# A change to a kernel

A Trainium2 kernel in raw Bass. Each change is traced through the code before it is run; then its result is given, and at the end why.

## The inputs

From the reference program:

~~~python
D_MODEL = 1024
BATCH = 1
SEQ = 512
DEPTH = 2
N_MIXERS = 3
D_FF = 2816
LN_EPS = 1e-5
ALPHA = (2 * DEPTH) ** 0.25
BETA = (8 * DEPTH) ** -0.25
GRID_W = 64
NA_HEADS = 16
NA_HEAD_DIM = D_MODEL // NA_HEADS
NA_ROWS = 8
NA_COLS = 16
NA_QB = 16
HGRN_HEAD_DIM = 128
HGRN_HEADS = D_MODEL // HGRN_HEAD_DIM
HGRN_CHUNK = 64
S5_GROUP_CH = 16
S5_STATE = 64
S5_GROUPS = D_MODEL // S5_GROUP_CH
S5_GROUP_BLOCK = 16
N_NA_LAYERS = (DEPTH + N_MIXERS - 1) // N_MIXERS
N_HGRN_LAYERS = (DEPTH + N_MIXERS - 2) // N_MIXERS
N_S5_LAYERS = (DEPTH + N_MIXERS - 3) // N_MIXERS
kernel_name = 'hybrid_na_hgrn2_s5_macaron_deepnorm_encoder'
_drawn_inputs = setup_inputs
def setup_inputs(seed: int = 0) -> dict:
    key = jax.random.key(seed)
    ks = jax.random.split(key, 24)
    d = D_MODEL
    def nrm(k, shape, s):
        return jax.random.normal(k, shape, jnp.float32) * s
    s5_shape = (N_S5_LAYERS, 2, S5_GROUPS, S5_STATE)
    n_idx = jnp.arange(S5_STATE, dtype=jnp.float32)
    return {
        'x': nrm(ks[0], (BATCH, SEQ, d), 1.0),
        'c': nrm(ks[1], (BATCH, d), 1.0),
        'ada_w': nrm(ks[2], (DEPTH, d, 9 * d), d ** -0.5),
        'ada_b': nrm(ks[3], (DEPTH, 9 * d), 0.01),
        'ln_g': 1.0 + nrm(ks[4], (DEPTH, 3, d), 0.01),
        'ln_b': nrm(ks[5], (DEPTH, 3, d), 0.01),
        'ffn_w_in': nrm(ks[6], (DEPTH, 2, d, 2 * D_FF), d ** -0.5),
        'ffn_w_out': nrm(ks[7], (DEPTH, 2, D_FF, d), BETA * D_FF ** -0.5),
        'na_w_qkv': nrm(ks[8], (N_NA_LAYERS, d, 3 * d), d ** -0.5),
        'na_rpb': nrm(ks[9], (N_NA_LAYERS, NA_HEADS, 2 * NA_ROWS - 1, 2 * NA_COLS - 1), 0.1),
        'na_w_out': nrm(ks[10], (N_NA_LAYERS, d, d), BETA * d ** -0.5),
        'hgrn_w_in': nrm(ks[11], (N_HGRN_LAYERS, d, 5 * d), d ** -0.5),
        'hgrn_lb_logits': nrm(ks[12], (2, DEPTH, d), 0.1),
        'hgrn_norm_g': 1.0 + nrm(ks[13], (N_HGRN_LAYERS, d), 0.01),
        'hgrn_w_out': nrm(ks[14], (N_HGRN_LAYERS, d, d), BETA * d ** -0.5),
        's5_a_re': -0.5 + nrm(ks[15], s5_shape, 0.01),
        's5_a_im': math.pi * n_idx + nrm(ks[16], s5_shape, 0.01),
        's5_log_dt': jax.random.uniform(ks[17], (N_S5_LAYERS, 2, S5_GROUPS), jnp.float32, math.log(1e-3), math.log(1e-1)),
        's5_b_re': nrm(ks[18], (N_S5_LAYERS, S5_GROUPS, S5_STATE, S5_GROUP_CH), (2 * S5_GROUP_CH) ** -0.5),
        's5_b_im': nrm(ks[19], (N_S5_LAYERS, S5_GROUPS, S5_STATE, S5_GROUP_CH), (2 * S5_GROUP_CH) ** -0.5),
        's5_c_re': nrm(ks[20], (N_S5_LAYERS, S5_GROUPS, S5_GROUP_CH, S5_STATE), S5_STATE ** -0.5),
        's5_c_im': nrm(ks[21], (N_S5_LAYERS, S5_GROUPS, S5_GROUP_CH, S5_STATE), S5_STATE ** -0.5),
        's5_d': nrm(ks[22], (N_S5_LAYERS, d), 1.0),
        's5_w_out': nrm(ks[23], (N_S5_LAYERS, d, 2 * d), BETA * d ** -0.5),
    }
def setup_inputs(seed=0):
    import zlib
    import numpy as np
    out = dict(_drawn_inputs(seed))
    spreads = {}
    factors = {'ada_b': 7.337, 'na_rpb': 8.0, 'hgrn_lb_logits': 8.0, 'hgrn_norm_g': 8.0}
    for name, (base, spread) in spreads.items():
        noise = np.random.default_rng([zlib.crc32(name.encode()), seed]).standard_normal(out[name].shape)
        drawn = base * np.exp(spread * noise) if base else spread * noise
        out[name] = jnp.asarray(drawn.astype(out[name].dtype))
    for name, factor in factors.items():
        out[name] = (out[name] * factor).astype(out[name].dtype)
    return out
~~~

## The kernel

This version passes the check below. Parts that the changes do not touch are left out, as marked.

~~~python
from contextlib import ExitStack
import concourse.bass as bass
from concourse import mybir
class Phase:
    def __init__(self, kind, iters, body, kt, ffn=None, layer=None, sub=None, half=None, tile0=0, mixer=None, last=False,
                 per_tile=1, ln=None):
        self.kind, self.iters, self.body, self.kt = kind, iters, body, kt
        self.ffn, self.layer, self.sub, self.half, self.tile0 = ffn, layer, sub, half, tile0
        self.mixer, self.last, self.per_tile, self.ln = mixer, last, per_tile, ln
        self.ada = None
class AdaRide:
    def __init__(self, n, ride0, layer, half0, start=0):
        self.n, self.ride0, self.layer, self.half0, self.start = n, ride0, layer, half0, start
P = 128
# ... lines 15 to 21 left out
T = 512
D = 1024
KT = D // P
# ... lines 25 to 32 left out
NA_HEADS = 16
HD = D // NA_HEADS
# ... lines 35 to 37 left out
KEYS = ROWS * KW
KEY_START = [0, 8, 24, 32]
VARIANT = [0, 1, 1, 2]
SHIFT = [16, 8, 0]
# ... lines 42 to 51 stand in the diff
class Semaphores:
    def __init__(self, sem):
        self.w_hi_done = sem("w_hi_done")
        self.w_lo_done = sem("w_lo_done")
        self.unit_done = sem("unit_done")
# ... lines 57 to 80 left out
        self.h_ready = sem("h_ready")
        self.x_ready = sem("x_ready")
        self.const_done = sem("const_done")
# ... lines 84 to 124 left out
        self.ev_done = sem("ev_done")
        self.qs_done = sem("qs_done")
        self.gs_done = sem("gs_done")
        self.vtok_mm = sem("vtok_mm")
        self.vtok_ready = sem("vtok_ready")
        self.f_done = sem("f_done")
        self.k1_done = sem("k1_done")
        self.lg_done = sem("lg_done")
        self.cum_done = sem("cum_done")
        self.dd_done = sem("dd_done")
        self.e1_done = sem("e1_done")
        self.e2_done = sem("e2_done")
        self.gs1_done = sem("gs1_done")
        self.gs2_done = sem("gs2_done")
# ... lines 139 to 144 stand in the diff
        self.kkt_mm = sem("kkt_mm")
        self.kkt_ready = sem("kkt_ready")
        self.pp_mm = sem("pp_mm")
        self.st_done = sem("st_done")
        self.inter_mm = sem("inter_mm")
        self.osq_done = sem("osq_done")
        self.ms_mm = sem("ms_mm")
        self.lnv_done = sem("lnv_done")
        self.hrstd_done = sem("hrstd_done")
        self.n1_done = sem("n1_done")
        self.n2_done = sem("n2_done")
        self.hhi_done = sem("hhi_done")
        self.ho_ready = sem("ho_ready")
        self.hconst = sem("hconst")
        self.am_zero = sem("am_zero")
# ... lines 160 to 169 left out
        for half, pairs in enumerate(HALF_PAIRS):
# ... lines 171 to 179 left out
    half, ride = [4, 0], 0
# ... lines 181 to 185 left out
    unit = pair = otile = stat = 0
    uses, last_user = [0] * 5, [None] * 5
    for n, ph in enumerate(phases):
        ph.n = n
        ph.u0, ph.p0, ph.y0, ph.t0 = unit, pair, otile, stat
        ph.uses, ph.last_user = list(uses), list(last_user)
# ... lines 192 to 203 left out
def build(nc, x_in, c_in, ada_w, ada_b, ln_g, ln_b, ffn_w_in, ffn_w_out, na_w_qkv, na_rpb, na_w_out,
# ... lines 205 to 207 left out
    with ctx:
        def sb(name, shape, dt=F32, where=ctx):
            return where.enter_context(nc.sbuf_tensor(name, shape, dt))
        sb("lead", [P, 96])
        x = sb("x", [P, KT, T])
        h_hi = sb("h_hi", [P, KT, T], F32R)
        h_lo = sb("h_lo", [P, KT, T], F32R)
# ... lines 215 to 218 left out
        sq = sb("sq", [P, T])
        zsum = sb("zsum", [P, T])
        qsum = sb("qsum", [P, T])
        mean = sb("mean", [P, T])
        tok = sb("tok", [P, 4, T // P])
        h32 = [sb(f"h32_{i}", [P, T]) for i in range(2)]
        ident = sb("ident", [P, P])
        mean_w = sb("mean_w", [P, P])
        head_w = sb("head_w", [P, P])
        one = sb("one", [P, 1])
        eps_col = sb("eps_col", [P, 1])
        vec = sb("vec", [P, 3, P])
        c_silu = sb("c_silu", [P, KT])
        mods = sb("mods", [P, LAYERS, MODS, KT])
        A = sb("A", [P, NLN, KT])
        B = sb("B", [P, NLN, KT])
        M = sb("M", [P, NLN, KT])
        AG = sb("AG", [P, NLN, KT])
        AB = sb("AB", [P, NLN, KT])
        lb = sb("lb", [P, 2, KT])
        lb1 = sb("lb1", [P, 2, KT])
        small = sb("small", [P, 4, 2 * KT])
        sb("gap", [P, 120])
        reg = ExitStack()
# ... lines 243 to 246 left out
        reg = ExitStack()
# ... lines 248 to 255 left out
        reg = ExitStack()
# ... lines 257 to 273 left out
        reg = ExitStack()
        with reg:
            ohg_hi = sb("ohg_hi", [P, KT, T], F32R, where=reg)
            ohg_lo = sb("ohg_lo", [P, KT, T], F32R, where=reg)
# ... lines 278 to 280 left out
            q_raw = sb("q_raw", [P, T], where=reg)
            q_sig = sb("q_sig", [P, T], where=reg)
            v_raw = sb("v_raw", [P, T], where=reg)
# ... lines 284 to 289 stand in the diff
            e1 = [sb(f"e1_{d}", [P, T], where=reg) for d in range(2)]
            am = [sb(f"am{d}", [P, T], where=reg) for d in range(2)]
            st = [sb(f"st{d}", [P, NCH - 1, P], where=reg) for d in range(2)]
            gam = [sb(f"gam{d}", [P, NCH], where=reg) for d in range(2)]
            gam_t = [sb(f"gam_t{d}", [P, NCH], where=reg) for d in range(2)]
            keep = [sb(f"keep{d}", [P, T], BF16, where=reg) for d in range(2)]
# ... lines 296 to 302 stand in the diff
        block = ctx.enter_context(nc.Block())
# ... lines 304 to 310 stand in the diff
        def unit_of(ph, i, s):
            return ph.u0 + ph.body * i + s
        def source(ph, i, s):
            if ph.kind == "in":
                col = (ph.tile0 + s // 2) * P + (F if s % 2 else 0)
                return win[ph.layer, ph.sub, :, :, bass.ds(i * (2 * P) + col, P)]
# ... lines 317 to 323 stand in the diff
            k0 = ph.tile0 + (s % 2) * ph.kt
            return wout[ph.layer, ph.sub, :, k0:k0 + ph.kt, bass.ds(i * (2 * P) + (s // 2) * P, P)]
        def slot_free(eng, sem, ph, i, s):
# ... lines 327 to 329 left out
            else:
                eng.wait_ge(sem, unit_of(ph, i, s) - ph.body + 1)
        def lot(ph, i, s):
# ... lines 333 to 345 stand in the diff
                        convert(nxt, 0, s)
                    if s < ph.body:
                        finish(ph, ph.iters - 1, s)
# ... lines 349 to 434 left out
        def _(act):
# ... lines 436 to 439 left out
            def finish(ph, i, s):
# ... lines 441 to 451 left out
                if ph.kind == "na":
# ... lines 453 to 457 left out
                    if s == 2:
# ... lines 459 to 461 left out
                        for cb in range(CB):
                            k0 = KEY_START[cb]
# ... lines 464 to 483 stand in the diff
            def end(ph, i):
                if ph.kind == "na":
# ... lines 486 to 489 left out
                    for hp in range(2):
                        head = i * 2 + hp
                        act.wait_ge(S.neg_done, head + 1)
                        for cb in range(CB):
                            ins = nc.scalar.activation(p_sb[hp][:, cb], p_sb[hp][:, cb], ACT.Exp,
                                                       bias=p_neg[hp][:, cb:cb + 1], accum_out=p_sum[hp][:, cb:cb + 1])
# ... lines 496 to 525 stand in the diff
                    if n * KT + k >= 2:
                        act.wait_ge(S.h_ready, n * KT + k - 1)
                    nc.scalar.activation(h32[k % 2][:], x[:, k, :], ACT.Identity, bias=B[:, n, k:k + 1], scale=A[:, n, k:k + 1])
                    nc.scalar.activation(h_hi[:, k, :], x[:, k, :], ACT.Identity, bias=B[:, n, k:k + 1],
                                         scale=A[:, n, k:k + 1]).then_inc(S.h_hi_done, 1)
# ... lines 531 to 561 left out
        def _(dve):
# ... lines 563 to 571 left out
            def finish(ph, i, s):
# ... lines 573 to 582 left out
                if ph.kind == "out" and s % ph.per_tile == ph.per_tile - 1:
# ... lines 584 to 593 left out
                    else:
# ... lines 595 to 602 left out
                        nc.vector.tensor_scalar(xo, zt[j % 2][:], 1.0, None, ALU.mult).then_inc(S.x_copied, 1)
                if ph.kind == "na" and s == 1:
                    dve.wait_ge(S.unit_done, unit_of(ph, i, s) + 1)
# ... lines 606 to 611 stand in the diff
                        head = i * 2 + hp
                        dve.wait_ge(S.s_mm, head + 1)
                        dve.wait_ge(S.bias_done, head + 1)
# ... lines 615 to 639 left out
                    dve.wait_ge(S.o_copied, i + 1)
                    nc.vector.tensor_scalar(ona_hi[:, bass.ds(i, 1)], zt[0][:], 1.0, None, ALU.mult).then_inc(S.o_hi_done, 1)
# ... lines 642 to 722 stand in the diff
                if k == 0:
                    if not (isinstance(slot, int) and slot == 0):
# ... lines 725 to 882 left out
        def _(pool):
            nc.gpsimd.memset(ident[:], 0.0).then_inc(S.hconst, 1)
            pool.wait_ge(S.hconst, 1)
            nc.gpsimd.affine_select(out=ident[:], in_=ident[:], compare_op=ALU.not_equal, fill=1.0, base=0,
                                    pattern=[[-1, P]], channel_multiplier=1).then_inc(S.const_done, 1)
            nc.gpsimd.memset(zsum[:], 0.0).then_inc(S.tab_zero, 1)
# ... lines 889 to 894 stand in the diff
                nc.gpsimd.memset(qsum[:], 0.0).then_inc(S.zeroed, 1)
                pool.wait_ge(S.zeroed, 2 * (n + 1))
# ... lines 897 to 934 left out
            def hgrn_constants():
# ... lines 936 to 943 left out
                for d in range(2):
# ... lines 945 to 959 left out
                    nc.gpsimd.tensor_copy(tri[d][:], tri_f[:]).then_inc(S.hconst, 1)
                    done += 1
# ... lines 962 to 979 stand in the diff
            for ph in phases:
                if ph.kind == "na":
                    pool.wait_ge(S.unit_done, ph.u0)
                    make_mask()
                    make_bias(0)
                    with pool.Fori(1, ph.iters) as i:
                        make_bias(i)
# ... lines 987 to 993 stand in the diff
                        restart_sums(0)
                        nc.gpsimd.memset(sq[:], 0.0).then_inc(S.qsum_done, 2)
                        nc.gpsimd.memset(qsum[:], 0.0).then_inc(S.zsum_done, 1)
# ... lines 997 to 1010 left out
        def _(pe):
            def unit(ph, i, s, bank, hi, lo, first, start, stop, ready=None, at0=0, between=None):
                pe.wait_ge(S.w_lo_done, unit_of(ph, i, s) + 1)
                for k in range(ph.kt):
                    if ready is not None:
                        pe.wait_ge(ready[0], ready[1] + k + 1)
                    if between is not None and k == ph.kt - 2:
                        between(ph)
                    a, b = hi[:, at0 + k, :], lo[:, at0 + k, :]
                    nc.tensor.matmul(ps[:, bank, :], w_hi[s][:, k, :], a, start=start and k == 0, stop=False)
                    nc.tensor.matmul(ps[:, bank, :], w_hi[s][:, k, :], b, start=False, stop=False)
                    ins = nc.tensor.matmul(ps[:, bank, :], w_lo[s][:, k, :], a, start=False, stop=stop and k == ph.kt - 1)
                ins.then_inc(S.unit_done, 1)
# ... lines 1024 to 1102 left out
            def values(i, hp):
# ... lines 1104 to 1109 left out
                r = slice(64 * hp, 64 * hp + 64)
                for w in range(CB * 2):
                    cb = w // 2
# ... lines 1113 to 1163 stand in the diff
                        c = slice((ch // 2) * P, (ch // 2 + 1) * P)
# ... lines 1165 to 1189 stand in the diff
                ins = nc.tensor.transpose(ps[:, 6, t * P:t * P + rows], vrow[0:rows, t, :], ident[0:rows, 0:rows])
            ins.then_inc(S.vec_mm, 1)
# ... lines 1192 to 1201 left out
            for ph in phases:
# ... lines 1203 to 1241 left out
                if ph.kind == "na":
                    def proj(i, s):
                        if isinstance(i, int):
                            ready = (S.h_ready, KT) if s == 0 else None
                        else:
                            pe.wait_ge([S.q_ready, S.k_ready, S.v_ready][s], i)
                            ready = None
                        unit(ph, i, s, s, h_hi, h_lo, None, True, True, ready)
                    for s in range(3):
                        proj(0, s)
                    with pe.Fori(1, ph.iters) as i:
                        for s in range(3):
                            proj(i, s)
                            attend(i - 1, s)
# ... lines 1256 to 1277 stand in the diff
                for half in range(2):
                    for k in range(4):
# ... lines 1280 to 1305 left out
~~~

## The check

Each version is built for the chip and then run in the instruction-level simulator with its race detector on. The run must end, and the outputs must be finite and agree with the reference within bounds. A version can fail by a data race, a semaphore race, a deadlock, NaN or inf, wrong values, a read of memory that it has not written, or a refusal by the build. The simulator fills memory that was never written with NaN and refuses most reads of bytes that still belong to an earlier tile. The race detector takes semaphore waits and drains, with what follows from them, as order. Queue order serves between TensorE's matmuls and transposes, except in the row-tile case below; on another engine it does not order a compute instruction's write after an earlier compute instruction's read, whatever the distance. It also counts as data races, when nothing orders them, two engines on one PSUM bank and 32-partition quadrant, reads included; two matmuls from different row tiles of one tiling mode into one bank and quadrant; and two Pool instructions in which different Q7 cores both read or both write the same 16 partitions, the cores being counted from each operand's start partition. A wait on an engine's compute instruction covers its earlier compute instructions. Most reads of SBUF or PSUM bytes last written under another tensor's name are refused, padding included.

## Change 1, to the kernel above

~~~diff
--- before.py
+++ after.py
@@ -42,10 +42,13 @@
 RPB_R, RPB_C = 15, 31
 TAB_C = 64
 HEADS = 8
+HG_COL = [2, 3, 1, 0, 4]
+HG_BANK = [0, 1, 2, 0, 1]
 CH = 64
 NCH = T // CH
 HALF_PAIRS = [12, 10]
 NLN = 6
+PIPELINED = ("hg",)
 DVE_CENTRED = 4
 HM = D // 2
 HT = HM // P
@@ -139,6 +142,7 @@
         self.gam_done = sem("gam_done")
         self.qq_done = sem("qq_done")
         self.kk_done = sem("kk_done")
+        self.early_done = sem("early_done")
         self.qg_done = sem("qg_done")
         self.a_mm = sem("a_mm")
         self.am_ready = sem("am_ready")
@@ -284,6 +288,9 @@
             f_sig = [sb(f"f_sig{d}", [P, T], where=reg) for d in range(2)]
             gt_raw = sb("gt_raw", [P, T], where=reg)
             gt_sig = sb("gt_sig", [P, T], where=reg)
+            gt = sb("gt", [P, T], where=reg)
+            osq = sb("osq", [P, T], where=reg)
+            hold = sb("hold", [P, 2], where=reg)
             kk = [zt[0], zt[1]]
             lg = [sb(f"lg{d}", [P, T], where=reg) for d in range(2)]
             cum = [sb(f"cum{d}", [P, T], where=reg) for d in range(2)]
@@ -296,7 +303,12 @@
             tri = [sb(f"tri{d}", [P, P], U8, where=reg) for d in range(2)]
             tri_f = sb("tri_f", [P, P], where=reg)
             v_tok = h32[0]
-            kk_tok = [f_sig[0], f_sig[1]]
+            on = h32[1]
+            kk_tok = [zsum, qsum]
+            qg = [sq, mean]
+            kk_early = [lg[0], lg[1]]
+            def half_of(tile, d):
+                return tile[:].rearrange("p (c t) -> p c t", t=CH)[:, :, d * (CH // 2):(d + 1) * (CH // 2)]
         table = nc.dram_tensor("bias_rows", [NA_HEADS, RPB_R + 1, TAB_C], F32)
         ps = ctx.enter_context(nc.psum_tensor("ps", [P, 8, 512], F32))
         S = Semaphores(lambda name: ctx.enter_context(nc.semaphore(name)))
@@ -304,7 +316,7 @@
         win = ffn_w_in.rearrange("l s (k p) n -> l s p k n", p=P)
         wqkv = na_w_qkv.rearrange("l (k p) n -> l p k n", p=P)
         wna = na_w_out.rearrange("l (k p) n -> l p k n", p=P)
-        whg = hgrn_w_in.rearrange("l (k p) n -> l p k n", p=P)
+        whg = hgrn_w_in.rearrange("l (k p) (c n) -> l p k c n", p=P, n=D)
         whgo = hgrn_w_out.rearrange("l (k p) n -> l p k n", p=P)
         wout = ffn_w_out.rearrange("l s (k p) n -> l s p k n", p=P)
         ada = ada_w.rearrange("l (k p) n -> l k p n", p=P)
@@ -317,7 +329,7 @@
             if ph.kind == "na":
                 return wqkv[0, :, :, bass.ds(i * P + s * D, P)]
             if ph.kind == "hg":
-                return whg[0, :, :, bass.ds(i * P + s * D, P)]
+                return whg[0, :, :, HG_COL[s], bass.ds(i * P if HG_COL[s] else i * 2 * HD, P)]
             if ph.ffn is None:
                 w = wna if ph.mixer == "na" else whgo
                 return w[0, :, :, bass.ds(i * (4 * P) + s * P, P)]
@@ -333,13 +345,20 @@
             return i * 16 + 16 * (ph.uses[s] + 1)
         def drive(eng, convert, finish, end, after, ride=None):
             for n, ph in enumerate(phases):
-                with eng.Fori(1, ph.iters) as i:
+                def steps(i):
                     for s in range(ph.body):
                         convert(ph, i, s)
                         finish(ph, i - 1, s)
                         if ride is not None and ph.ada is not None:
                             ride(ph, i, s)
                     end(ph, i - 1)
+                first = 1
+                if ph.kind in PIPELINED:
+                    steps(1)
+                    steps(2)
+                    first = 3
+                with eng.Fori(first, ph.iters) as i:
+                    steps(i)
                 nxt = phases[n + 1] if n + 1 < len(phases) else None
                 for s in range(max(ph.body, 4)):
                     if nxt is not None and s < min(nxt.body, 4):
@@ -464,20 +483,74 @@
                             ins = nc.scalar.activation(v_win[:, cb], v[:, :, k0:k0 + KW], ACT.Copy)
                         ins.then_inc(S.v_ready, 1)
                 if ph.kind == "hg":
+                    hgrn_step(ph, i, s)
+            def hgrn_step(ph, i, s):
+                later = not (isinstance(i, int) and i == 0)
+                bank = ps[:, HG_BANK[s], :]
+                if s in (0, 1):
                     act.wait_ge(S.unit_done, unit_of(ph, i, s) + 1)
-                    bank = ps[:, [0, 1, 2, 0, 1][s], :]
-                    if s == 0:
-                        if not (isinstance(i, int) and i == 0):
-                            act.wait_ge(S.ho_ready, i)
-                        nc.scalar.activation(q_raw[:], bank, ACT.Copy)
-                        nc.scalar.activation(q_sig[:], bank, ACT.Sigmoid).then_inc(S.ev_done, 1)
+                    if later:
+                        act.wait_ge(S.k1_done, i * 2 + s - 1)
+                    nc.scalar.activation(f_sig[s][:], bank, ACT.Sigmoid).then_inc(S.ev_done, 1)
+                    if later:
+                        hgrn_keys(i - 1, s)
                     if s == 1:
-                        nc.scalar.activation(v_raw[:], bank, ACT.Copy).then_inc(S.ev_done, 1)
-                    if s in (2, 3):
-                        nc.scalar.activation(f_sig[s - 2][:], bank, ACT.Sigmoid).then_inc(S.ev_done, 1)
-                    if s == 4:
-                        nc.scalar.activation(gt_raw[:], bank, ACT.Copy)
-                        nc.scalar.activation(gt_sig[:], bank, ACT.Sigmoid).then_inc(S.ev_done, 1)
+                        log_f(i, 0)
+                if s == 2:
+                    log_f(i, 1)
+                    act.wait_ge(S.unit_done, unit_of(ph, i, s) + 1)
+                    if later:
+                        act.wait_ge(S.vtok_mm, i)
+                    nc.scalar.activation(v_raw[:], bank, ACT.Copy).then_inc(S.ev_done, 1)
+                    for d in range(2):
+                        n = i * 2 + d
+                        act.wait_ge(S.dd_done, n + 1)
+                        if later:
+                            act.wait_ge(S.qg_done, n - 1)
+                        nc.scalar.activation(e1[d][:], lg[d][:], ACT.Exp).then_inc(S.e1_done, 1)
+                        nc.scalar.activation(lg[d][:], lg[d][:], ACT.Exp, scale=-1.0).then_inc(S.e2_done, 1)
+                if s == 3:
+                    act.wait_ge(S.unit_done, unit_of(ph, i, s) + 1)
+                    if later:
+                        act.wait_ge(S.qq_done, i * 2)
+                        act.wait_ge(S.qs_done, i)
+                        act.wait_ge(S.n1_done, i - 1)
+                    nc.scalar.activation(q_raw[:], bank, ACT.Copy)
+                    nc.scalar.activation(q_sig[:], bank, ACT.Sigmoid).then_inc(S.ev_done, 1)
+                    if later:
+                        square(i - 1)
+                    act.wait_ge(S.vtok_mm, i + 1)
+                    nc.scalar.activation(v_tok[:], ps[:, 3, :], ACT.Copy).then_inc(S.vtok_ready, 1)
+                if s == 4:
+                    act.wait_ge(S.unit_done, unit_of(ph, i, s) + 1)
+                    if later:
+                        act.wait_ge(S.gs_done, i)
+                    nc.scalar.activation(gt_raw[:], bank, ACT.Copy)
+                    nc.scalar.activation(gt_sig[:], bank, ACT.Sigmoid).then_inc(S.ev_done, 1)
+                    for d in range(2):
+                        n = i * 2 + d
+                        act.wait_ge(S.gs2_done, n + 1)
+                        if later:
+                            act.wait_ge(S.st_done, (n - 1) * (NCH - 1))
+                        lo = 1 - d
+                        nc.scalar.activation(gam[d][:, lo:lo + NCH - 1], gam_t[d][:, lo:lo + NCH - 1], ACT.Exp).then_inc(S.gam_done, 1)
+                    if later:
+                        root(i - 1, i + 1)
+            def log_f(i, d):
+                act.wait_ge(S.f_done, i * 2 + d + 1)
+                nc.scalar.activation(lg[d][:], f_sig[d][:], ACT.Ln).then_inc(S.lg_done, 1)
+            def hgrn_keys(j, d):
+                act.wait_ge(S.kkt_mm, j * 2 + d + 1)
+                nc.scalar.activation(kk_tok[d][:], ps[:, 3, :], ACT.Copy).then_inc(S.kkt_ready, 1)
+            def square(j):
+                act.wait_ge(S.inter_mm, j * 2 + 2)
+                nc.scalar.activation(osq[:], ps[:, 7, :], ACT.Square).then_inc(S.osq_done, 1)
+            def root(j, heads_gated):
+                act.wait_ge(S.qs_done, heads_gated)
+                act.wait_ge(S.ms_mm, j + 1)
+                nc.scalar.activation(q_sig[:], ps[:, 3, :], ACT.Ln, bias=eps_col[:]).then_inc(S.lnv_done, 1)
+                act.wait_ge(S.lnv_done, j + 1)
+                nc.scalar.activation(q_sig[:], q_sig[:], ACT.Exp, scale=-0.5).then_inc(S.hrstd_done, 1)
             def wait_heads(i):
                 if not (isinstance(i, int) and i == 0):
                     act.wait_ge(S.s_mm, i * 2)
@@ -496,30 +569,11 @@
                         ins.then_inc(S.exp_done, 1)
                     act.wait_ge(S.pt_mm, i * 2 + 2)
                     nc.scalar.activation(p_key[1][:], ps[:, 5:7, :], ACT.Copy).then_inc(S.pt_ready1, 1)
-                if ph.kind == "hg":
-                    act.wait_ge(S.vtok_mm, i + 1)
-                    nc.scalar.activation(v_tok[:], ps[:, 3, :], ACT.Copy).then_inc(S.vtok_ready, 1)
+                if ph.kind == "hg" and isinstance(i, int) and i == ph.iters - 1:
                     for d in range(2):
-                        n = i * 2 + d
-                        act.wait_ge(S.f_done, n + 1)
-                        nc.scalar.activation(lg[d][:], f_sig[d][:], ACT.Ln).then_inc(S.lg_done, 1)
-                    for d in range(2):
-                        n = i * 2 + d
-                        act.wait_ge(S.dd_done, n + 1)
-                        nc.scalar.activation(e1[d][:], lg[d][:], ACT.Exp).then_inc(S.e1_done, 1)
-                        nc.scalar.activation(lg[d][:], lg[d][:], ACT.Exp, scale=-1.0).then_inc(S.e2_done, 1)
-                        act.wait_ge(S.gs2_done, n + 1)
-                        lo = 1 - d
-                        nc.scalar.activation(gam[d][:, lo:lo + NCH - 1], gam_t[d][:, lo:lo + NCH - 1], ACT.Exp).then_inc(S.gam_done, 1)
-                    for d in range(2):
-                        act.wait_ge(S.kkt_mm, i * 2 + d + 1)
-                        nc.scalar.activation(kk_tok[d][:], ps[:, 3, :], ACT.Copy).then_inc(S.kkt_ready, 1)
-                    act.wait_ge(S.inter_mm, i * 2 + 2)
-                    nc.scalar.activation(v_raw[:], ps[:, 7, :], ACT.Square).then_inc(S.osq_done, 1)
-                    act.wait_ge(S.ms_mm, i + 1)
-                    nc.scalar.activation(q_sig[:], ps[:, 3, :], ACT.Ln, bias=eps_col[:]).then_inc(S.lnv_done, 1)
-                    act.wait_ge(S.lnv_done, i + 1)
-                    nc.scalar.activation(q_sig[:], q_sig[:], ACT.Exp, scale=-0.5).then_inc(S.hrstd_done, 1)
+                        hgrn_keys(i, d)
+                    square(i)
+                    root(i, ph.iters)
             def make_h(n):
                 for k in range(KT):
                     act.wait_ge(S.norm_done, n * KT + k + 1)
@@ -606,6 +660,8 @@
                     if not (isinstance(i, int) and i == 0):
                         dve.wait_ge(S.s_mm, i * 2)
                     nc.vector.tensor_copy(k_sb[:].rearrange("p a b -> p (a b)"), ps[:, 1, :]).then_inc(S.k_ready, 1)
+                if ph.kind == "hg":
+                    hgrn_step(i, s)
             def end(ph, i):
                 if ph.kind == "na":
                     for hp in range(2):
@@ -642,81 +698,109 @@
                     dve.wait_ge(S.o_hi_done, i + 1)
                     nc.vector.tensor_tensor(ona_lo[:, bass.ds(i, 1)], zt[0][:], ona_hi[:, bass.ds(i, 1)].bitcast(F32),
                                             ALU.subtract).then_inc(S.o_ready, 1)
-                if ph.kind == "hg":
-                    hgrn_end(ph, i)
-            def hgrn_end(ph, i):
-                chunked = [lambda a: a.rearrange("p (c t) -> p c t", t=CH)] * 2
-                for d in range(2):
-                    n = i * 2 + d
-                    dve.wait_ge(S.ev_done, i * 5 + 3 + d)
-                    nc.vector.tensor_scalar(f_sig[d][:], f_sig[d][:], lb1[:, d, bass.ds(i, 1)], lb[:, d, bass.ds(i, 1)],
-                                            ALU.mult, ALU.add).then_inc(S.f_done, 1)
-                    dve.wait_ge(S.f_done, n + 1)
-                    nc.vector.tensor_scalar(kk[d][:], f_sig[d][:], -1.0, 1.0, ALU.mult, ALU.add).then_inc(S.k1_done, 1)
-                for d in range(2):
-                    n = i * 2 + d
-                    step = 1 - 2 * d
-                    dve.wait_ge(S.am_zero, 3)
-                    dve.wait_ge(S.lg_done, n + 1)
-                    if not (isinstance(i, int) and i == 0):
-                        dve.wait_ge(S.inter_mm, i * 2)
-                    nc.vector.tensor_tensor_scan(out=cum[d][:, ::step], data0=keep[d][:, ::step], data1=lg[d][:, ::step],
-                                                 initial=0.0, op0=ALU.mult, op1=ALU.add).then_inc(S.cum_done, 1)
-                    dve.wait_ge(S.cum_done, n + 1)
-                    b = cum[d][:].rearrange("p (c t) -> p c t", t=CH)
-                    ref = CH // 2 - d
-                    last = (CH - 1) * (1 - d)
-                    nc.vector.tensor_tensor(lg[d][:].rearrange("p (c t) -> p c t", t=CH), b,
-                                            b[:, :, ref:ref + 1].to_broadcast([P, NCH, CH]), ALU.subtract).then_inc(S.dd_done, 1)
-                    lo = 1 - d
-                    fro = d
-                    nxt = b[:, lo:lo + NCH - 1, ref:ref + 1].rearrange("p a b -> p (a b)")
-                    end_ = b[:, fro:fro + NCH - 1, last:last + 1].rearrange("p a b -> p (a b)")
-                    mine = b[:, fro:fro + NCH - 1, ref:ref + 1].rearrange("p a b -> p (a b)")
-                    g = gam_t[d][:, lo:lo + NCH - 1]
-                    nc.vector.tensor_tensor(g, end_, mine, ALU.subtract).then_inc(S.gs1_done, 1)
-                    dve.wait_ge(S.gs1_done, n + 1)
-                    nc.vector.tensor_tensor(g, g, nxt, ALU.add).then_inc(S.gs2_done, 1)
-                for d in range(2):
-                    n = i * 2 + d
-                    dve.wait_ge(S.e1_done, n + 1)
+                if ph.kind == "hg" and isinstance(i, int) and i == ph.iters - 1:
+                    masked(i, 0)
+                    masked(i, 1)
+                    states(i, 0)
+                    states(i, 1)
+                    normed(i)
+            def hgrn_step(i, s):
+                later = not (isinstance(i, int) and i == 0)
+                if s in (0, 1):
+                    if later:
+                        masked(i - 1, s)
+                    forget(i, s)
+                if s == 1:
+                    decay(i, 0)
+                    if later:
+                        states(i - 1, 0)
+                if s == 2:
+                    decay(i, 1)
+                    if later:
+                        states(i - 1, 1)
+                if s == 3:
+                    for d in range(2):
+                        n = i * 2 + d
+                        dve.wait_ge(S.k1_done, n + 1)
+                        dve.wait_ge(S.e2_done, n + 1)
+                        nc.vector.tensor_tensor(kk[d][:], kk[d][:], lg[d][:], ALU.mult).then_inc(S.kk_done, 1)
+                        dve.wait_ge(S.kk_done, n + 1)
+                        nc.vector.tensor_copy(half_of(kk_early[d], d), half_of(kk[d], d))
+                        nc.vector.memset(half_of(kk_early[d], 1 - d), 0.0).then_inc(S.early_done, 1)
                     dve.wait_ge(S.qs_done, i + 1)
-                    nc.vector.tensor_tensor(e1[d][:], q_raw[:], e1[d][:], ALU.mult).then_inc(S.qq_done, 1)
-                    dve.wait_ge(S.k1_done, n + 1)
-                    dve.wait_ge(S.e2_done, n + 1)
-                    nc.vector.tensor_tensor(kk[d][:], kk[d][:], lg[d][:], ALU.mult).then_inc(S.kk_done, 1)
-                for d in range(2):
-                    n = i * 2 + d
-                    dve.wait_ge(S.am_zero, 3)
-                    dve.wait_ge(S.a_mm, n + 1)
-                    if not (isinstance(i, int) and i == 0):
-                        dve.wait_ge(S.inter_mm, i * 2)
-                    nc.vector.copy_predicated(am[d][:].rearrange("p (a b) -> p a b", b=P),
-                                              tri[d][:].rearrange("p (a b) -> p a b", a=1).to_broadcast([P, T // P, P]),
-                                              ps[:, 4, :].rearrange("p (a b) -> p a b", b=P)).then_inc(S.am_ready, 1)
-                for d in range(2):
-                    n = i * 2 + d
-                    dve.wait_ge(S.pp_mm, n + 1)
-                    dve.wait_ge(S.gam_done, n + 1)
-                    order = list(range(NCH))[::1 - 2 * d]
-                    for m, ch in enumerate(order[:-1]):
-                        new = ps[:, 5 + ch % 2, (ch // 2) * P:(ch // 2 + 1) * P]
-                        if m == 0:
-                            nc.vector.tensor_copy(st[d][:, m], new).then_inc(S.st_done, 1)
-                        else:
-                            dve.wait_ge(S.st_done, n * (NCH - 1) + m)
-                            nc.vector.scalar_tensor_tensor(out=st[d][:, m], in0=st[d][:, m - 1], scalar=gam[d][:, ch:ch + 1],
-                                                           in1=new, op0=ALU.mult, op1=ALU.add).then_inc(S.st_done, 1)
-                dve.wait_ge(S.hrstd_done, i + 1)
-                nc.vector.tensor_tensor(q_raw[:], ps[:, 7, :], q_sig[:], ALU.mult).then_inc(S.n1_done, 1)
-                dve.wait_ge(S.n1_done, i + 1)
-                dve.wait_ge(S.gs_done, i + 1)
-                nc.vector.scalar_tensor_tensor(out=gt_raw[:], in0=q_raw[:], scalar=vec[:, 2, bass.ds(i, 1)], in1=gt_raw[:],
+                    for d in range(2):
+                        n = i * 2 + d
+                        dve.wait_ge(S.e1_done, n + 1)
+                        nc.vector.tensor_tensor(e1[d][:], q_raw[:], e1[d][:], ALU.mult).then_inc(S.qq_done, 1)
+                if s == 4 and later:
+                    normed(i - 1)
+            def forget(i, d):
+                n = i * 2 + d
+                dve.wait_ge(S.ev_done, i * 5 + d + 1)
+                nc.vector.tensor_scalar(f_sig[d][:], f_sig[d][:], lb1[:, d, bass.ds(i, 1)], lb[:, d, bass.ds(i, 1)],
+                                        ALU.mult, ALU.add).then_inc(S.f_done, 1)
+                dve.wait_ge(S.f_done, n + 1)
+                if not (isinstance(i, int) and i == 0):
+                    dve.wait_ge(S.kkt_mm, n - 1)
+                nc.vector.tensor_scalar(kk[d][:], f_sig[d][:], -1.0, 1.0, ALU.mult, ALU.add).then_inc(S.k1_done, 1)
+            def decay(i, d):
+                n = i * 2 + d
+                step = 1 - 2 * d
+                dve.wait_ge(S.am_zero, 3)
+                dve.wait_ge(S.lg_done, n + 1)
+                nc.vector.tensor_tensor_scan(out=cum[d][:, ::step], data0=keep[d][:, ::step], data1=lg[d][:, ::step],
+                                             initial=0.0, op0=ALU.mult, op1=ALU.add).then_inc(S.cum_done, 1)
+                dve.wait_ge(S.cum_done, n + 1)
+                b = cum[d][:].rearrange("p (c t) -> p c t", t=CH)
+                ref = CH // 2 - d
+                last = (CH - 1) * (1 - d)
+                nc.vector.tensor_tensor(lg[d][:].rearrange("p (c t) -> p c t", t=CH), b,
+                                        b[:, :, ref:ref + 1].to_broadcast([P, NCH, CH]), ALU.subtract).then_inc(S.dd_done, 1)
+                lo = 1 - d
+                fro = d
+                nxt = b[:, lo:lo + NCH - 1, ref:ref + 1].rearrange("p a b -> p (a b)")
+                end_ = b[:, fro:fro + NCH - 1, last:last + 1].rearrange("p a b -> p (a b)")
+                mine = b[:, fro:fro + NCH - 1, ref:ref + 1].rearrange("p a b -> p (a b)")
+                g = gam_t[d][:, lo:lo + NCH - 1]
+                if not (isinstance(i, int) and i == 0):
+                    dve.wait_ge(S.gam_done, n - 1)
+                nc.vector.tensor_tensor(g, end_, mine, ALU.subtract).then_inc(S.gs1_done, 1)
+                dve.wait_ge(S.gs1_done, n + 1)
+                nc.vector.tensor_tensor(g, g, nxt, ALU.add).then_inc(S.gs2_done, 1)
+            def masked(j, d):
+                n = j * 2 + d
+                dve.wait_ge(S.am_zero, 3)
+                dve.wait_ge(S.a_mm, n + 1)
+                if not (isinstance(j, int) and j == 0):
+                    dve.wait_ge(S.inter_mm, j * 2)
+                nc.vector.memset(hold[:, d:d + 1], 0.0)
+                nc.vector.copy_predicated(am[d][:].rearrange("p (a b) -> p a b", b=P),
+                                          tri[d][:].rearrange("p (a b) -> p a b", a=1).to_broadcast([P, T // P, P]),
+                                          ps[:, 4, :].rearrange("p (a b) -> p a b", b=P)).then_inc(S.am_ready, 1)
+            def states(j, d):
+                n = j * 2 + d
+                dve.wait_ge(S.pp_mm, n + 1)
+                dve.wait_ge(S.gam_done, n + 1)
+                order = list(range(NCH))[::1 - 2 * d]
+                for m, ch in enumerate(order[:-1]):
+                    new = ps[:, 5 + ch % 2, (ch // 2) * P:(ch // 2 + 1) * P]
+                    if m == 0:
+                        nc.vector.tensor_copy(st[d][:, m], new).then_inc(S.st_done, 1)
+                    else:
+                        dve.wait_ge(S.st_done, n * (NCH - 1) + m)
+                        nc.vector.scalar_tensor_tensor(out=st[d][:, m], in0=st[d][:, m - 1], scalar=gam[d][:, ch:ch + 1],
+                                                       in1=new, op0=ALU.mult, op1=ALU.add).then_inc(S.st_done, 1)
+            def normed(j):
+                dve.wait_ge(S.hrstd_done, j + 1)
+                nc.vector.tensor_tensor(on[:], ps[:, 7, :], q_sig[:], ALU.mult).then_inc(S.n1_done, 1)
+                dve.wait_ge(S.n1_done, j + 1)
+                dve.wait_ge(S.gs_done, j + 1)
+                nc.vector.scalar_tensor_tensor(out=on[:], in0=on[:], scalar=vec[:, 2, bass.ds(j, 1)], in1=gt[:],
                                                op0=ALU.mult, op1=ALU.mult).then_inc(S.n2_done, 1)
-                dve.wait_ge(S.n2_done, i + 1)
-                nc.vector.tensor_scalar(ohg_hi[:, bass.ds(i, 1)], gt_raw[:], 1.0, None, ALU.mult).then_inc(S.hhi_done, 1)
-                dve.wait_ge(S.hhi_done, i + 1)
-                nc.vector.tensor_tensor(ohg_lo[:, bass.ds(i, 1)], gt_raw[:], ohg_hi[:, bass.ds(i, 1)].bitcast(F32),
+                dve.wait_ge(S.n2_done, j + 1)
+                nc.vector.tensor_scalar(ohg_hi[:, bass.ds(j, 1)], on[:], 1.0, None, ALU.mult).then_inc(S.hhi_done, 1)
+                dve.wait_ge(S.hhi_done, j + 1)
+                nc.vector.tensor_tensor(ohg_lo[:, bass.ds(j, 1)], on[:], ohg_hi[:, bass.ds(j, 1)].bitcast(F32),
                                         ALU.subtract).then_inc(S.ho_ready, 1)
             def ada_steps(slot, k, w, width, arrived):
                 dve.wait_ge(*arrived)
@@ -889,6 +973,8 @@
             def restart_sums(n):
                 if n > 0:
                     pool.wait_ge(S.stat_done, 2 * n)
+                    if n == 4:
+                        pool.wait_ge(S.inter_mm, 2 * HEADS)
                 else:
                     pool.wait_ge(S.tab_init, 16)
                 nc.gpsimd.memset(zsum[:], 0.0).then_inc(S.zeroed, 1)
@@ -962,18 +1048,22 @@
                     pool.wait_ge(S.hconst, done)
                 nc.gpsimd.memset(tri_f[:, 0:1], 0.0).then_inc(S.am_zero, 1)
             def gates(i):
-                pool.wait_ge(S.ev_done, i * 5 + 1)
+                later = not (isinstance(i, int) and i == 0)
+                pool.wait_ge(S.ev_done, i * 5 + 4)
                 nc.gpsimd.tensor_tensor(q_raw[:], q_raw[:], q_sig[:], ALU.mult).then_inc(S.qs_done, 1)
                 pool.wait_ge(S.ev_done, i * 5 + 5)
-                nc.gpsimd.tensor_tensor(gt_raw[:], gt_raw[:], gt_sig[:], ALU.mult).then_inc(S.gs_done, 1)
+                if later:
+                    pool.wait_ge(S.n2_done, i)
+                nc.gpsimd.tensor_tensor(gt[:], gt_raw[:], gt_sig[:], ALU.mult).then_inc(S.gs_done, 1)
                 for d in range(2):
                     n = i * 2 + d
                     lo = 1 - d
                     pool.wait_ge(S.qq_done, n + 1)
                     pool.wait_ge(S.gam_done, n + 1)
-                    pool.wait_ge(S.gs2_done, n + 1)
+                    if later:
+                        pool.wait_ge(S.inter_mm, n - 1)
                     part = lambda a: a.rearrange("p (c t) -> p c t", t=CH)[:, lo:lo + NCH - 1]
-                    nc.gpsimd.tensor_tensor(part(cum[d][:]), part(e1[d][:]),
+                    nc.gpsimd.tensor_tensor(part(qg[d][:]), part(e1[d][:]),
                                             gam[d][:, lo:lo + NCH - 1].rearrange("p (a b) -> p a b", b=1).to_broadcast([P, NCH - 1, CH]),
                                             ALU.mult).then_inc(S.qg_done, 1)
             first = True
@@ -987,7 +1077,8 @@
                 if ph.kind == "hg":
                     pool.wait_ge(S.unit_done, ph.u0)
                     hgrn_constants()
-                    with pool.Fori(0, ph.iters) as i:
+                    gates(0)
+                    with pool.Fori(1, ph.iters) as i:
                         gates(i)
                 if ph.kind == "out" and ph.last:
                     if first:
@@ -1113,51 +1204,45 @@
                     ins = nc.tensor.matmul(ps[r, 7, (CB - 1 - cb) * P:(CB - cb) * P], v_key[:, w, r], p_key[hp][:, w, :],
                                            start=w % 2 == 0, stop=w % 2 == 1)
                 ins.then_inc(S.pv_mm, 1)
-            def hgrn(i, part):
-                first = isinstance(i, int) and i == 0
-                if part == 0:
-                    pe.wait_ge(S.ev_done, i * 5 + 2)
-                    if first:
-                        pe.wait_ge(S.const_done, 3)
-                    else:
-                        pe.wait_ge(S.lnv_done, i)
-                    for b in range(T // P):
-                        ins = nc.tensor.transpose(ps[:, 3, b * P:(b + 1) * P], v_raw[:, b * P:(b + 1) * P], ident[:])
-                    ins.then_inc(S.vtok_mm, 1)
-                if part in (1, 2):
-                    d = part - 1
-                    n = i * 2 + d
+            def values_by_token(i):
+                pe.wait_ge(S.ev_done, i * 5 + 3)
+                if not (isinstance(i, int) and i == 0):
+                    pe.wait_ge(S.kkt_ready, i * 2)
+                for b in range(T // P):
+                    ins = nc.tensor.transpose(ps[:, 3, b * P:(b + 1) * P], v_raw[:, b * P:(b + 1) * P], ident[:])
+                ins.then_inc(S.vtok_mm, 1)
+            def hgrn(j, part):
+                first = isinstance(j, int) and j == 0
+                if part in (0, 1):
+                    d = part
+                    n = j * 2 + d
                     pe.wait_ge(S.kk_done, n + 1)
                     pe.wait_ge(S.qq_done, n + 1)
-                    if part == 2 or not first:
+                    if part == 1 or not first:
                         pe.wait_ge(S.am_ready, n)
-                    half = CH // 2
-                    for ch in range(NCH):
-                        key0 = CH * (ch % 2)
-                        col0 = P * (ch // 2)
-                        early, late = (0, half) if d == 0 else (half, 0)
-                        nc.tensor.matmul(ps[key0:key0 + CH, 4, col0 + key0 + late:col0 + key0 + late + half],
-                                         kk[d][:, ch * CH:(ch + 1) * CH], e1[d][:, ch * CH + late:ch * CH + late + half],
-                                         start=True, stop=True)
-                        e = slice(ch * CH + early, ch * CH + early + half)
-                        ins = nc.tensor.matmul(ps[key0 + early:key0 + early + half, 4, e], kk[d][:, e], e1[d][:, e],
-                                               start=True, stop=True)
+                    pe.wait_ge(S.early_done, n + 1)
+                    for part_of, keys_of in ((1 - d, kk[d]), (d, kk_early[d])):
+                        for b in range(T // P):
+                            two = slice(b * P // CH, (b + 1) * P // CH)
+                            a = ps[:, 4, :].rearrange("p (c t) -> p c t", t=CH)[:, two, part_of * (CH // 2):(part_of + 1) * (CH // 2)]
+                            ins = nc.tensor.matmul(a, keys_of[:, b * P:(b + 1) * P], half_of(e1[d], part_of)[:, two, :], start=True, stop=True)
                     ins.then_inc(S.a_mm, 1)
-                    if d == 0:
-                        pe.wait_ge(S.vtok_ready, i + 1)
+                    if d == 1:
+                        pe.wait_ge(S.kkt_ready, n)
+                    elif first:
+                        pe.wait_ge(S.vtok_ready, 1)
                     else:
-                        pe.wait_ge(S.kkt_ready, n)
+                        pe.wait_ge(S.lnv_done, j)
                     for b in range(T // P):
                         c = slice(b * P, (b + 1) * P)
                         ins = nc.tensor.transpose(ps[:, 3, c], kk[d][:, c], ident[:])
                     ins.then_inc(S.kkt_mm, 1)
-                if part in (3, 4):
-                    d = part - 3
-                    n = i * 2 + d
+                if part in (1, 2):
+                    d = part - 1
+                    n = j * 2 + d
+                    pe.wait_ge(S.vtok_ready, j + 1)
                     pe.wait_ge(S.kkt_ready, n + 1)
-                    if d == 1:
-                        pe.wait_ge(S.st_done, n * (NCH - 1))
-                    elif not first:
+                    if d == 1 or not first:
                         pe.wait_ge(S.st_done, n * (NCH - 1))
                     for ch in range(NCH):
                         r = slice(CH * (ch % 2), CH * (ch % 2 + 1))
@@ -1165,25 +1250,28 @@
                         ins = nc.tensor.matmul(ps[:, 5 + ch % 2, (ch // 2) * P:(ch // 2 + 1) * P], kk_tok[d][r, c], v_tok[r, c],
                                                start=True, stop=True)
                     ins.then_inc(S.pp_mm, 1)
-                if part == 4:
+                if part == 3:
+                    if not first:
+                        pe.wait_ge(S.n1_done, j)
                     for d in range(2):
-                        n = i * 2 + d
-                        if d == 0 and not first:
-                            pe.wait_ge(S.n1_done, i)
+                        n = j * 2 + d
                         pe.wait_ge(S.am_ready, n + 1)
                         for b in range(T // P):
                             c = slice(b * P, (b + 1) * P)
                             nc.tensor.matmul(ps[:, 7, c], v_tok[:, c], am[d][:, c], start=d == 0 and b == 0, stop=False,
                                              skip_group_check=True)
+                    for d in range(2):
+                        n = j * 2 + d
                         pe.wait_ge(S.qg_done, n + 1)
                         order = list(range(NCH))[::1 - 2 * d]
                         for m, ch in enumerate(order[1:]):
                             pe.wait_ge(S.st_done, n * (NCH - 1) + m + 1)
-                            ins = nc.tensor.matmul(ps[:, 7, ch * CH:(ch + 1) * CH], st[d][:, m], cum[d][:, ch * CH:(ch + 1) * CH],
+                            ins = nc.tensor.matmul(ps[:, 7, ch * CH:(ch + 1) * CH], st[d][:, m], qg[d][:, ch * CH:(ch + 1) * CH],
                                                    start=False, stop=d == 1 and m == NCH - 2, skip_group_check=True)
                         ins.then_inc(S.inter_mm, 1)
-                    pe.wait_ge(S.osq_done, i + 1)
-                    nc.tensor.matmul(ps[:, 3, :], head_w[:], v_raw[:], start=True, stop=True).then_inc(S.ms_mm, 1)
+                if part == 4:
+                    pe.wait_ge(S.osq_done, j + 1)
+                    nc.tensor.matmul(ps[:, 3, :], head_w[:], osq[:], start=True, stop=True).then_inc(S.ms_mm, 1)
             pe.wait_ge(S.const_done, 3)
             pe.wait_ge(S.small_in, 16 * 7)
             for t, rows in enumerate((120, 120, 48)):
@@ -1256,22 +1344,27 @@
                     for s in range(3):
                         attend(ph.iters - 1, s)
                 if ph.kind == "hg":
-                    banks = [0, 1, 2, 0, 1]
                     def proj(i, s):
                         u = i * 5 + s
-                        if not isinstance(i, int) or s >= 3:
+                        if not (isinstance(i, int) and i == 0) or s >= 3:
                             pe.wait_ge(S.ev_done, u - [1, 1, 4, 2, 2][s])
-                        unit(ph, i, s, banks[s], h_hi, h_lo, None, True, True, (S.h_ready, 4 * KT) if isinstance(i, int) and s == 0 else None)
+                        unit(ph, i, s, HG_BANK[s], h_hi, h_lo, None, True, True,
+                             (S.h_ready, 4 * KT) if isinstance(i, int) and i == 0 and s == 0 else None)
+                    def head(i):
+                        for s in range(5):
+                            proj(i, s)
+                            if s == 4:
+                                pe.wait_ge(S.vtok_ready, i + 1)
+                            hgrn(i - 1, s)
+                            if s == 3:
+                                values_by_token(i)
                     for s in range(5):
                         proj(0, s)
-                    with pe.Fori(1, ph.iters) as i:
-                        for s in range(3):
-                            proj(i, s)
-                            hgrn(i - 1, s)
-                        hgrn(i - 1, 3)
-                        hgrn(i - 1, 4)
-                        proj(i, 3)
-                        proj(i, 4)
+                        if s == 3:
+                            values_by_token(0)
+                    head(1)
+                    with pe.Fori(2, ph.iters) as i:
+                        head(i)
                     for s in range(5):
                         hgrn(ph.iters - 1, s)
             for t in range(T // P):
~~~

### Trace

1. Hunks, in order.
- Constants: `HG_COL`, `HG_BANK`, `PIPELINED`; semaphore `early_done`.
- SBUF: new `gt`, `osq`, `hold`; `on = h32[1]`; `kk_tok = [zsum, qsum]`; `qg = [sq, mean]`; `kk_early = lg`; `half_of`.
- `whg` gains a column-block axis; `source` indexes it.
- `drive` peels trips 1 and 2 for "hg".
- ScalarE: `hgrn_step`, `log_f`, `hgrn_keys`, `square`, `root`; the `end` work remains for the last head.
- VectorE: `hgrn_step`, `forget`, `decay`, `masked`, `states`, `normed`.
- Pool: `restart_sums` waits `inter_mm` at n == 4; `gates` writes `gt` and `qg`, trip 0 peeled.
- TensorE: `values_by_token`, five `hgrn` parts on banks 3 to 7, `head(i)` with trip 1 peeled.

2. Weight columns. Old s = 0..4 read q, v, f0, f1, gate from blocks 0..4. New order is f0, f1, v, q, gate with blocks 2, 3, 1, 0, 4, matching the evacuations. `i * 2 * HD` is i*128 = `i * P`. Same bytes.

3. Banks 0 to 2. `ev_done` rises once per s. Unit (i,3), bank 0, waits u-2 = 5i+1, the f0 read; (i,4) waits 5i+2, the f1 read; (i,0) waits 5i-1, the q read; (i,1) waits 5i, the gate read; (i,2) waits 5i-2, the v read. Each is the last reader of its bank. Only ScalarE reads them.

4. Peeling. `steps(1)` calls `finish(ph, 0, s)`, so `later` is false. `steps(2)` gives i = 1, j = 0 as ints, so `masked(0, d)` skips `inter_mm`. The loop from 3 has j >= 1. TensorE `head(1)` has j = 0, its loop j >= 1. `end` acts only on int 7. Heads 0 to 7 each run once.

5. Does the start deadlock? TensorE runs units (0,0..3), then `values_by_token(0)` waits `ev_done` 3. ScalarE needs `f_done` 2 for `log_f(0,1)` before v; VectorE gives it from `ev_done` 1 and 2. Converts (1,0..2) need only units (0,0..2). After v, `dd_done` 1, 2 come from `decay`. q then needs unit (0,3), already issued, and `v_tok` needs `vtok_mm` 1. Pool's `gates(0)` gives `qs_done` 1 after `ev_done` 4, which lets `qq_done` reach 2. `hgrn(0,0)` then has `kk_done`, `qq_done`, `early_done` and `vtok_ready` 1. It starts.

6. A middle trip, i = 4, j = 3. Unit (4,0), part 0 gives `a_mm` 7, `kkt_mm` 7. ScalarE: f0, then keys(3,0), `kkt_ready` 7. VectorE: `masked(3,0)`, `am_ready` 7, then `forget(4,0)`. Unit (4,1), part 1: A waits `am_ready` 7, the transpose `kkt_ready` 7, then `pp_mm` 7. ScalarE: keys(3,1), `log_f(4,0)`. VectorE: `masked(3,1)`, `forget(4,1)`, `decay(4,0)`, `states(3,0)` to `st_done` 49. Unit (4,2), part 2 waits `kkt_ready` 8, `st_done` 49. Unit (4,3), part 3 needs `n1_done` 3, `qg_done` 8, `st_done` 56; all have producers not waiting on part 3. `square(3)` waits `inter_mm` 8, then `vtok_mm` 5 and `vtok_ready` 5. Unit (4,4), part 4, `ms_mm` 4, `root(3,5)`, `normed(3)`, `n2_done` 4, and Pool continues `gates(4)` with `gt`. No cycle.

7. Bank 3. `values_by_token(i)` waits `kkt_ready` 2i, the last key read. `ms` follows `pe.wait_ge(S.vtok_ready, i + 1)`. The next part 0 waits `lnv_done` j, the Ln read; its transposed values were read earlier. In part 1, `kkt_ready` n frees it. Ordered.

8. Banks 4 to 7. Part 0 waits `am_ready` 2j, part 1 waits 2j+1. Banks 5 and 6 wait `st_done` n*7; halves of the rows keep separate banks by `ch % 2`. Bank 7 waits `n1_done` j; `square(j-1)` was covered by part 4's `osq_done`. VectorE reads bank 7 after `hrstd_done`, which follows ScalarE's square through `ms_mm`. The one `start` in bank 7 clears the bits; the Trainium skill's PSUM page has later groups overwrite cleared columns and add on set ones, which suits d = 0 then d = 1.

9. Are the A products right? Late queries (half 1-d) meet all keys; early queries meet `kk_early`, whose other half is zero. For d = 0 early is tokens 0..31, for d = 1 32..63, as in the removed lines. Full 128-row blocks now hold cross-chunk products; the old code filled only the chunk-diagonal blocks and `copy_predicated` already selected by `tri`. Cross-chunk late queries have exponents at most zero, so no new large-by-large pair appears. The columns cover all 512.

10. `kk_early` aliases `lg`. The copy waits `kk_done` n+1, so the multiply has read `lg`. `early_done` on the memset covers the copy. The next `log_f(i,0)` comes after `hgrn_keys(i-1,1)` waiting `kkt_mm` 2i, which covers both A products. `forget` rewrites `kk[d]` after `kkt_mm` n-1 = 2(i-1)+d+1. Closed.

11. The e1 and e2 Exp pair: e2 overwrites `lg` right after e1 reads it on ScalarE, without a wait. Is this a new hazard? Both instructions and their adjacency are unaltered; only waits precede them. The check accepted this exact pair, so its constant is not contradicted, and no change exposes it.

12. `q_sig`. Pool's read is covered by `root`'s `qs_done`. The next sigmoid at (i,3) waits `n1_done` i-1, the `normed(i-2)` read. At the end, `root(7, 8)` lacks a direct wait on `normed(6)`. It waits `ms_mm` 8, after `osq_done` 8, after `inter_mm` 16, and part 3 for j = 7 waited `n1_done` 7. Ordered.

13. Other reuse.
- `f_sig`: `k1_done` 2i+s-1 is the previous head's; its Ln read is covered through `dd_done`.
- `e1`: `qg_done` n-1 is Pool's previous read.
- `gam`: `st_done` (n-1)*7 for states, and that same `qg_done` for Pool. `gam_t` waits `gam_done` n-1.
- `qg`: `inter_mm` n-1; d = 0 writes chunks 1..7, d = 1 chunks 0..6, exactly those read.
- `st`: `pp_mm` follows the previous part 3. `am`: `inter_mm` 2j.
- `v_raw`: `vtok_mm` i. `osq`: `inter_mm` 2j+2 follows the previous `ms`.
- `on`: the lo subtract's read precedes a later self-wait on `f_done` or `st_done`.
- `gt`: `n2_done` i. `gt_raw`: `gs_done` i.
- `hold` is only written, by VectorE, with self-waits between.

14. Borrowed statistics tiles. Their first use follows all of h through `h_ready`; `kkt_mm`, `qq_done` and `gam_done` bring in VectorE, Pool and ScalarE. Afterwards `restart_sums(4)` waits `inter_mm` 16, the last reads. Could that wait sit before `gates` on Pool? The visible call is in the out branch; the call for n = 4 is left out. It fits the out phase, whose previous head chain gives only `inter_mm` 14. `cum` no longer needs `inter_mm`, as TensorE does not read it now.

15. Space: 4104 bytes per partition more, with weight slots left out, so no total can be formed. New Pool operands are all SBUF at partition 0; `copy_predicated` has one PSUM data input. Legal.

16. Forecast: no fault is established. The riskiest access is the final `q_sig` rewrite, closed by `pe.wait_ge(S.n1_done, j)` in part 3. What remains open is the unseen space total and the unseen call of `restart_sums`. A pass is expected.

Verdict before the run: it passes the check (chance of passing: 79 in 100).

### Result

The version passed the check. It also gave the right result on a Trainium2 chip.

## Why change 1 passed

A near version produced NaN or inf:

~~~text
NonfiniteError: ps has 302 nonfinite elements, 0.4608154296875%
~~~

From that version to this one:

~~~diff
--- before.py
+++ after.py
@@ -143,4 +143,5 @@
         self.qq_done = sem("qq_done")
         self.kk_done = sem("kk_done")
+        self.early_done = sem("early_done")
         self.qg_done = sem("qg_done")
         self.a_mm = sem("a_mm")
@@ -306,4 +307,7 @@
             kk_tok = [zsum, qsum]
             qg = [sq, mean]
+            kk_early = [lg[0], lg[1]]
+            def half_of(tile, d):
+                return tile[:].rearrange("p (c t) -> p c t", t=CH)[:, :, d * (CH // 2):(d + 1) * (CH // 2)]
         table = nc.dram_tensor("bias_rows", [NA_HEADS, RPB_R + 1, TAB_C], F32)
         ps = ctx.enter_context(nc.psum_tensor("ps", [P, 8, 512], F32))
@@ -326,5 +330,5 @@
                 return wqkv[0, :, :, bass.ds(i * P + s * D, P)]
             if ph.kind == "hg":
-                return whg[0, :, :, HG_COL[s], bass.ds(i * P, P)]
+                return whg[0, :, :, HG_COL[s], bass.ds(i * P if HG_COL[s] else i * 2 * HD, P)]
             if ph.ffn is None:
                 w = wna if ph.mixer == "na" else whgo
@@ -721,4 +725,7 @@
                         dve.wait_ge(S.e2_done, n + 1)
                         nc.vector.tensor_tensor(kk[d][:], kk[d][:], lg[d][:], ALU.mult).then_inc(S.kk_done, 1)
+                        dve.wait_ge(S.kk_done, n + 1)
+                        nc.vector.tensor_copy(half_of(kk_early[d], d), half_of(kk[d], d))
+                        nc.vector.memset(half_of(kk_early[d], 1 - d), 0.0).then_inc(S.early_done, 1)
                     dve.wait_ge(S.qs_done, i + 1)
                     for d in range(2):
@@ -1214,7 +1221,10 @@
                     if part == 1 or not first:
                         pe.wait_ge(S.am_ready, n)
-                    for b in range(T // P):
-                        c = slice(b * P, (b + 1) * P)
-                        ins = nc.tensor.matmul(ps[:, 4, c], kk[d][:, c], e1[d][:, c], start=True, stop=True)
+                    pe.wait_ge(S.early_done, n + 1)
+                    for part_of, keys_of in ((1 - d, kk[d]), (d, kk_early[d])):
+                        for b in range(T // P):
+                            two = slice(b * P // CH, (b + 1) * P // CH)
+                            a = ps[:, 4, :].rearrange("p (c t) -> p c t", t=CH)[:, two, part_of * (CH // 2):(part_of + 1) * (CH // 2)]
+                            ins = nc.tensor.matmul(a, keys_of[:, b * P:(b + 1) * P], half_of(e1[d], part_of)[:, two, :], start=True, stop=True)
                     ins.then_inc(S.a_mm, 1)
                     if d == 1:
~~~

The place most likely to break was the score product in bank 4. At the product `e1[d]` is q times exp(b − ref) and `kk[d]` is (1 − f) times exp(ref − b), both exponents relative to the chunk's middle. For d = 0, early queries (tokens 0..31) have exponential factors of at least 1, and so do late keys. Multiplying those two halves can multiply two large numbers, in cells that `tri[d]` later discards.

The near version did exactly that: `kk[d][:, c], e1[d][:, c]` over whole 128-column blocks. Its message says `ps has 302 nonfinite elements, 0.4608154296875%`; 302 / 65,536 is that percentage, and 65,536 = 128 × 512 is one bank. Likely this is the view of `ps[:, 4, :]` that `copy_predicated` reads; the message names neither bank nor instruction. Whether those cells would harm a chip result was not run.

This version gives early queries `kk_early[d]`, whose late half `nc.vector.memset(half_of(kk_early[d], 1 - d), 0.0)` zeroes, and gives `kk[d]` only to late queries, whose decay factor is at most 1. The matmul waits `early_done`. The old kernel kept the pair apart with half-chunk matmuls. The deciding rule comes from the code's exponents and the message: discarded scores must still be finite. The `HG_COL` index edit changes no value, since `i * 2 * HD` is `i * P`.

The trace in hindsight. Step 9 decided it: early queries meet `kk_early`, "whose other half is zero", and "no new large-by-large pair appears". It does not say that the plain full product would overflow. Step 10 closes the alias of `lg`. The final weighing ranked the `q_sig` rewrite as riskiest instead. Step 11 leaned on acceptance of the same adjacent Exp pair; step 14 on a left-out call of `restart_sums`; step 15 on an unformed space total. The result settles that the build finds space and that the simulator accepts the statistics tiles' reuse; the Trainium2 run gave the right result.

To carry over. When small masked matmuls are merged into full blocks whose operands carry opposite exponential scalings, check which discarded cells pair two large factors, and that one factor is zeroed or bounded before the product.
